# A change to a kernel

A Trainium2 kernel in raw Bass for eight cores. Each change is traced through the code before it is run; then its result is given, and at the end why.

## The inputs

From the reference program:

~~~python
D_MODEL = 1024
BATCH = 16
SEQ = 256
DEPTH = 2
DEC_BATCH = 8
DEC_SEQ = 1024
PAST_LEN = 512
GRID_W = 64
N_EVEN = (DEPTH + 1) // 2
N_ODD = DEPTH // 2
D_MIX = D_MODEL
D_FF = 4 * D_MODEL
EPS = 1e-6
GLA_HEADS = 4
GLA_DK_HEAD = (D_MODEL // 2) // GLA_HEADS
GLA_DV_HEAD = (3 * D_MODEL // 4) // GLA_HEADS
GLA_DK = GLA_HEADS * GLA_DK_HEAD
GLA_DV = GLA_HEADS * GLA_DV_HEAD
GLA_LOWRANK = 16
GLA_TAU = 16.0
GLA_CHUNK = 64
FNET_WIDTH = D_MIX - GLA_DV
FNET_GROUPS = 4
FNET_GROUP_DIM = FNET_WIDTH // FNET_GROUPS
EV_SIZES = (GLA_DK, GLA_DK, GLA_DV, GLA_DV, GLA_LOWRANK, GLA_LOWRANK, FNET_WIDTH)
EV_IN = sum(EV_SIZES)
GMLP_WIDTH = D_MIX // 2
GMLP_GROUPS = 4
GMLP_GROUP_DIM = GMLP_WIDTH // GMLP_GROUPS
GMLP_CHUNK = 128
CONV_WIDTH = D_MIX - GMLP_WIDTH
CONV_K = 3
OD_SIZES = (2 * GMLP_WIDTH, CONV_WIDTH, CONV_WIDTH, CONV_WIDTH)
OD_IN = sum(OD_SIZES)
N_MOD = 6
kernel_name = "hybrid_diffusion_gla_fnet_gmlp_shortconv_step"
def setup_inputs(seed: int = 0) -> dict:
    key = jax.random.key(seed)
    ks = iter(jax.random.split(key, 40))
    nrm = lambda shape, s: jax.random.normal(next(ks), shape, jnp.float32) * s
    D = D_MODEL
    st_shape = (DEC_BATCH, N_EVEN, GLA_HEADS, GLA_DK_HEAD, GLA_DV_HEAD)
    return {
        "x_prompt": nrm((BATCH, SEQ, D), 1.0),
        "x_sample": nrm((DEC_BATCH, DEC_SEQ, D), 1.0),
        "state_gla_fwd": nrm(st_shape, 0.5),
        "state_gla_bwd": nrm(st_shape, 0.5),
        "c": nrm((DEC_BATCH, D), 1.0),
        "c_ctx": nrm((D,), 1.0),
        "ada_w": nrm((DEPTH, D, N_MOD * D), 0.5 * D ** -0.5),
        "ada_b": nrm((DEPTH, N_MOD * D), 0.02),
        "norm_mix_g": 1.0 + nrm((DEPTH, D), 0.02),
        "norm_ffn_g": 1.0 + nrm((DEPTH, D), 0.02),
        "ffn_w1": nrm((DEPTH, D, D_FF), D ** -0.5),
        "ffn_w2": nrm((DEPTH, D_FF, D), D_FF ** -0.5),
        "ev_w_in": nrm((N_EVEN, D, EV_IN), D ** -0.5),
        "ev_w_out": nrm((N_EVEN, D_MIX, D), D_MIX ** -0.5),
        "gla_w2_f": nrm((N_EVEN, GLA_LOWRANK, GLA_DK), GLA_LOWRANK ** -0.5),
        "gla_b2_f": nrm((N_EVEN, GLA_DK), 0.5),
        "gla_w2_b": nrm((N_EVEN, GLA_LOWRANK, GLA_DK), GLA_LOWRANK ** -0.5),
        "gla_b2_b": nrm((N_EVEN, GLA_DK), 0.5),
        "gla_norm_g": 1.0 + nrm((N_EVEN, GLA_DV_HEAD), 0.02),
        "od_w_in": nrm((N_ODD, D, OD_IN), D ** -0.5),
        "od_w_out": nrm((N_ODD, D_MIX, D), D_MIX ** -0.5),
        "gmlp_ws": nrm((N_ODD, GMLP_GROUPS, GMLP_CHUNK, GMLP_CHUNK), GMLP_CHUNK ** -0.5),
        "gmlp_b": 1.0 + nrm((N_ODD, GMLP_GROUPS, GMLP_CHUNK), 0.02),
        "conv_w": nrm((N_ODD, CONV_K, CONV_WIDTH), CONV_K ** -0.5),
        "final_norm_g": 1.0 + nrm((D,), 0.02),
    }
~~~

## The kernel

This version passes the check below. Parts that the changes do not touch are left out, as marked.

~~~python
import contextlib
import numpy as np
import concourse.bass as bass
import concourse.mybir as mybir
from concourse.bass_utils import run_bass_kernel_spmd
F32 = mybir.dt.float32
BF16 = mybir.dt.bfloat16
AF = mybir.ActivationFunctionType
ALU = mybir.AluOpType
NCORES = 8
D = 1024
NSLOT = 3
T_ALL = 1536
NMB = 3
EPS = 1e-6
MO = (2, 0, 1)
XP = (2, 0, 1)
def _consts():
# ... lines 19 to 25 left out
    cb = np.zeros((128, CB_W2), np.float32)
# ... lines 27 to 56 left out
CB_ID, CB_TRI, CB_MASK, CB_CS, CB_W2, CB_WST, CB_N = 0, 128, 384, 640, 896, 1920, 2432
# ... lines 58 to 64 left out
        self.at = {k: (i + 1) * step for i, k in enumerate(order or [])}
    def done(self, key):
        self.count += self.step
        if self.fixed:
            assert self.at[key] == self.count, (key, self.at[key], self.count)
        else:
            assert key not in self.at, key
            self.at[key] = self.count
        return self.sem, self.step
# ... lines 74 to 78 left out
    def wait_ge(self, event, key):
        value = event.at[key]
        if self.passed.get(event, 0) >= value:
            return
        if self.due:
            self.engine.wait_ge(*self.due)
        self.passed[event] = value
        self.due = (event.sem, value)
# ... lines 87 to 95 left out
def build():
# ... lines 97 to 101 left out
    x_d = din("xT", [NMB, 128, 8, 512])
# ... lines 103 to 106 left out
    wst_d = din("wst", [128, 512])
# ... lines 108 to 123 left out
    with contextlib.ExitStack() as es:
        def sb(name, shape, dt=F32):
            return es.enter_context(nc.sbuf_tensor("sb_" + name, list(shape), dt))
        def event(name, order=None, step=1):
            return Event(nc, es, name, order, step)
# ... lines 129 to 132 left out
        B = sb("B", [128, 8256], BF16)
        hT = sb("hT", [128, 8, T_ALL], BF16)
        slots = [sb("slot%d" % i, [128, 8192], BF16) for i in range(NSLOT)]
        cb = sb("cb", [128, CB_N], BF16)
        SR = sb("SR", [128, 2, 2, 192])
        pp = sb("pp", [128, PP_N])
        onesb = sb("onesb", [128, 128], BF16)
        cst = sb("cst", [128, 2])
# ... lines 141 to 144 left out
        lnr = sb("lnr", [128, 512])
# ... lines 146 to 151 left out
        xT = [xall[:, XP[m]] for m in range(NMB)]
# ... lines 153 to 214 left out
        acc = [B[:, (3 + i) * 1024:(4 + i) * 1024].bitcast(F32) for i in range(3)]
# ... lines 216 to 218 left out
        in_slot = [[] for _ in range(NSLOT)]
# ... lines 220 to 247 left out
        for i, key in enumerate(late):
# ... lines 249 to 265 left out
        def step_of(h, d, g, jj):
            s, blk = loc(d, g)
            return h * 6 + SORD.index(s), (jj if d == 0 else 1 - jj), blk
# ... lines 269 to 283 left out
        EVO = [(m, oc) for m in MO for oc in range(8)]
        TR_AFTER = {(2, 7): (0, 1, 2, 3), (0, 2): (4,), (0, 3): (5,), (0, 4): (6,), (0, 5): (7,)}
        JORD = [4 * m + k for m in MO for k in range(4)]
        GM_AFTER = {(2, 1): 7, (2, 3): 8, (2, 5): 9, (2, 7): 10, (0, 1): 11}
        PARTS = (slice(0, 320), slice(320, 512))
# ... lines 289 to 296 stand in the diff
            else:
                SQ1 += [(n, m, b * 4 + o, 0) for b in range(2) for m in MO for o in range(4)]
        SQ1 += [(4, LASTB, 4 + o, 1) for o in range(4)]
        def direct(n, m, c):
            return n == 4 and c >= (4 if m == LASTB else 7)
        ADDS = [u for u in SQ1 if u[2] and not direct(*u[:3])]
        RING = [u for u in SQ1 if not direct(*u[:3])]
        sq_at = {u: i for i, u in enumerate(RING)}
        def last_add(n, m):
            return [u for u in ADDS if u[:2] == (n, m)][-1]
        SHARED = (4, 5, 6)
        FIN = [(m, c, 0) for m in MO for c in range(8)] + [(LASTB, c, 1) for c in range(8)]
        def shared(m, c):
            return m != MO[0] and c in SHARED
        def sq_tile(n, m, c, part):
            if direct(n, m, c):
                return hT[:, c - 4 if m == LASTB else 4 + MO.index(m), 0:512]
            return sqf[sq_at[n, m, c, part] % 3]
        def sum_tile(n, m):
            if (n, m) == (4, LASTB):
                return hT[:, 6, 0:512]
            return sums[(n * 3 + MO.index(m)) % 2]
        d_pp, d_cb, d_cbw, d_wst, d_gbs = (landing("d_" + nm, [nm]) for nm in ("pp", "cb", "cbw", "wst", "gbs"))
        d_x = {m: [landing("d_x%d_%d" % (m, i), ["x"]) for i in range(4 if m == 2 else 2)] for m in range(3)}
        d_x2 = {m: [landing("d_xb%d_%d" % (m, i), [m]) for i in range(2)] for m in range(3)}
        d_w = [landing("d_slot%d" % i, [nm for nm in in_slot[i] if W[nm][2] is not None and nm != "dft"]) for i in range(NSLOT)]
        d_dft = landing("d_dft", ["dft"])
        d_ck = [landing("d_ck%d" % c, ["ada", "rows"]) for c in range(8)]
# ... lines 325 to 331 stand in the diff
        H_ACT = [(n, m, c) for n in range(4) for m in MO for c in range(8) if not (n == 0 and m == 2)]
        a_h = event("a_h", H_ACT)
        a_sg = event("a_sg", [u for m in MO for u in ([("a", j) for j in range(4 * m, 4 * m + 4)] +
                                                      [("b", g) for g in (2 * m, 2 * m + 1)])])
        a_q = event("a_q", [u[1:] for u in FILL if u[0] == "q"])
# ... lines 337 to 348 left out
        v_set = event("v_set", range(5))
# ... lines 350 to 373 left out
        RES += [("f", 1, 1, LASTB, 4 + o, 1) for o in range(4)]
# ... lines 375 to 383 left out
        a_g = event("a_g", [u[1:] for u in SQ1 if u[0] == 4 and shared(*u[1:3])])
        p_sp = event("p_sp", [(G, n, blk) for G in GS for n in range(2) for blk in range(2)
                              if not (n == 0 and SORD[G % 6] >= 4)])
        p_ac = event("p_ac", ADDS)
        p_sx = event("p_sx", [(G, blk) for G in GS if SORD[G % 6] >= 4 for blk in range(2)])
        t_ck = event("t_ck")
        t_st, t_ada, t_lr, t_fin, t_sg, t_xcs, t_q, t_k, t_v, t_a, t_b, t_tr, t_u, t_sc, t_o = (
            event("t_" + nm) for nm in ("st", "ada", "lr", "fin", "sg", "xcs", "q", "k", "v", "a", "b", "tr", "u", "sc", "o"))
        t_og, t_dft, t_out, t_w1, t_w2, t_gbc, t_z, t_gu, t_gv, t_gm = (
            event("t_" + nm) for nm in ("og", "dft", "out", "w1", "w2", "gbc", "z", "gu", "gv", "gm"))
        PE, ACT, DVE, POOL, SP = (Queue(e) for e in (nc.tensor, nc.scalar, nc.vector, nc.gpsimd, nc.sync))
        psum = {}
        slot_end = {}
        class Banks:
# ... lines 398 to 400 left out
            def take(self, key, event_, done_key):
# ... lines 402 to 406 left out
                psum[key] = psf[bank]
                return psum[key]
        emptied = {}
        main, aux = Banks(range(6)), Banks((6, 7))
        def parts_of(l, hf, b, m):
            return 2 if (l, hf, b, m) == (1, 1, 1, LASTB) else 1
# ... lines 413 to 419 left out
        def x_done(m, c):
            return d_x[m][c // (2 if m == 2 else 4)], "x"
        def slot_of(name):
            return slots[W[name][0]]
        def loaded(name):
            return d_w[W[name][0]], name
        def tensor_program():
            mm = nc.tensor.matmul
            def stat0(m, c):
                if c == 0:
                    aux.take(("st", 0, m), a_ln, (0, m, 0))
                PE.wait_ge(a_sq, (0, m, c))
                i = SQ0.index((0, m, c)) % 8
                PE(mm(psum["st", 0, m][:], onesb[:], B[:, i * 512:(i + 1) * 512], start=c == 0, stop=c == 7)).then_inc(*t_st.done((0, m, c)))
            def stat(n, m, part=0):
                ps = aux.take(("st", n, m, part), a_ln, (n, m, part))
                cs = cols(n, m, 7, part)
                PE.wait_ge(p_ac, last_add(n, m))
                i = PE(mm(ps[:, cs], onesb[:], sum_tile(n, m)[:, cs], start=True, stop=n < 4))
                for c in range(8):
                    if direct(n, m, c):
                        PE.wait_ge(a_sq, (n, m, c, part))
                        i = PE(mm(ps[:, cs], onesb[:], sq_tile(n, m, c, part)[:, cs], start=False, stop=c == 7))
                i.then_inc(*t_st.done((n, m, part)))
            def ada(l, b):
# ... lines 445 to 448 left out
                PE.wait_ge(a_sc, 0)
                for oc in range(8):
                    for kc in range(8):
                        i = PE(mm(ps[:, oc * 2:oc * 2 + 2], w[:, kc, oc * 128:(oc + 1) * 128], scT[:, kc * 2:kc * 2 + 2],
# ... lines 453 to 455 left out
            def channels(out, w, col, ncol, n, m):
                for kc in range(8):
                    PE.wait_ge(*h_done(n, m, kc))
                    i = PE(mm(out, w[:, kc, col:col + ncol], hT[:, kc, msl(m)], start=kc == 0, stop=kc == 7))
                return i
            def tokens(out, w, col, ncol, n, j):
                for kc in range(8):
# ... lines 463 to 468 stand in the diff
            wE = slots[2][:, 0:6400].rearrange("p (k n) -> p k n", k=8)
            wC, wG = wE[:, :, 0:288], wE[:, :, 288:800]
            wGb = slots[0][:, 0:2048].rearrange("p (k n) -> p k n", k=8)
            FIRST = [("lr", 2), ("fin", 2, 0), ("fin", 2, 1), ("sg", 8), ("sg", 9), ("sg", 10)]
# ... lines 473 to 475 left out
            for kc in range(8):
                ps = aux.take(("ck", kc), v_pm, kc)
                w = slots[kc // 4][:, kc % 4 * 2048:(kc % 4 + 1) * 2048].rearrange("p (k n) -> p k n", k=8)
                PE.wait_ge(d_ck[kc], "rows")
                PE.wait_ge(a_sc, 0)
                for b in range(2):
                    for k in range(8):
# ... lines 483 to 488 stand in the diff
                    if u[0] == "lr":
                        i = PE(mm(ps[0:32, :], wC[:, kc, 0:32], h, start=kc == 0, stop=kc == 7))
                    elif u[0] == "fin":
                        i = PE(mm(ps[:], wC[:, kc, 32 + u[2] * 128:160 + u[2] * 128], h, start=kc == 0, stop=kc == 7))
                    else:
                        i = PE(mm(ps[:], hT[:, kc, tsl(u[1])], wG[:, kc, :], start=kc == 0, stop=kc == 7))
                    if kc == 7 and u[0] == "lr":
                        i.then_inc(*t_lr.done(2))
                    elif kc == 7 and u[0] == "fin":
# ... lines 498 to 513 stand in the diff
                    channels(ps[0:32, :], wC, 0, 32, 0, m).then_inc(*t_lr.done(m))
                for c2 in range(2):
                    unit += 1
                    next_unit()
                    if m != 2:
# ... lines 519 to 527 left out
                for j in xcs_of(m):
# ... lines 529 to 532 left out
                    PE.wait_ge(d_cb, "cb")
                    for c2 in range(2):
# ... lines 535 to 539 left out
                        i_ = PE(mm(ps[:, c2 * 256:(c2 + 1) * 256], lt, cs64, start=True, stop=True))
# ... lines 541 to 556 left out
            def fill(u):
                kind = u[0]
                if kind == "q":
                    _, h, m = u
                    ps = quick.take(u, a_q, (h, m))
                    channels(ps[:], head_weight(h), 0, 128, 0, m).then_inc(*t_q.done((h, m)))
                elif kind == "k":
                    _, h, m = u
                    ps = quick.take(u, v_k, (h, m))
                    channels(ps[:], head_weight(h), 128, 128, 0, m).then_inc(*t_k.done((h, m)))
                elif kind == "v":
                    _, h, g = u
# ... lines 569 to 575 left out
                elif kind == "gs":
                    _, sq_, c2 = u
                    d256 = slots[2][:, 7168:8192].rearrange("p (j k n) -> p j k n", j=2, k=2)
                    ps = quick.take(u, *((a_gs, sq_) if c2 else (v_gs, sq_)))
                    PE.wait_ge(v_xcs, 11)
                    for jj in range(2):
                        for k in range(2):
                            i = PE(mm(ps[:, 0:256], xcs[:, 8 + 2 * sq_ + jj, c2, k * 128:(k + 1) * 128], d256[:, jj, k, :],
# ... lines 584 to 586 left out
                elif kind == "gl":
                    c2 = u[1]
                    dv = slots[1][:].rearrange("p (k j t) -> p k j t", k=2, j=8)
                    for par in range(2):
# ... lines 591 to 593 left out
                        for jq in range(4):
                            for k in range(2):
                                i = PE(mm(ps[:], xcs[:, par * 4 + jq, c2, k * 128:(k + 1) * 128], dv[:, k, par * 4 + jq, :],
# ... lines 597 to 648 left out
            def scores(h, g):
                ps = quick.take(("sc", h, g), v_msk, (h, g))
                for jj in range(2):
                    for d in range(2):
                        s, blk = loc(d, g)
                        o = jj * 256 + d * 128
                        PE.wait_ge(v_qe, h * 6 + SORD.index(s))
# ... lines 656 to 658 left out
            def outputs(h, g):
                par = h % 2
                at = ats[P2.index((h, g)) % 2]
# ... lines 662 to 722 left out
            def ffn(l):
                n = 1 + 2 * l
                for hf in range(2):
# ... lines 726 to 738 left out
                    for b in range(2):
                        name = ("w2", l, hf, b)
                        w = v3(slot_of(name), 16, 512)
                        for mi, m in enumerate(MO):
                            for part in range(parts_of(l, hf, b, m)):
                                for o in range(4):
# ... lines 745 to 747 left out
                                    cs = cols(n + 1, m, b * 4 + o, part) if hf else slice(0, 512)
                                    ps = main.take(("w2",) + key, v_res, ("f",) + key)
                                    PE.wait_ge(*loaded(name))
                                    for kc in range(16):
                                        PE.wait_ge(v_sqr, (l, hf, kc // 8, m, kc % 8))
                                        i = PE(mm(ps[:, cs], w[:, kc, o * 128:(o + 1) * 128], aT[:, kc, msl(m)][:, cs],
# ... lines 754 to 758 left out
            def ffn_stats(l, p):
                n = 2 + 2 * l
                if p in ((17, 22) if l else (18, 22)):
                    stat(n, MO[(p - 17) // 4])
                if l and p == 26:
                    stat(n, MO[2])
            for e, (m, oc) in enumerate(EVO):
                if e in (12, 20):
                    stat(1, MO[(e - 12) // 8])
# ... lines 768 to 772 left out
            for mi, m in enumerate(MO):
                for oc in range(8):
                    if mi == 0 and oc == 5:
                        stat(2, MO[2])
# ... lines 777 to 792 left out
            def spatial(j):
                ps = main.take(("gm", j), v_ga, j)
                PE.wait_ge(a_v1, j)
                PE.wait_ge(d_wst, "wst")
                for g in range(4):
                    i = PE(mm(ps[:, g * 128:(g + 1) * 128], v1[:, j, g * 128:(g + 1) * 128], wsT(g), start=True, stop=True))
# ... lines 799 to 805 left out
            for e, (m, oc) in enumerate(EVO):
                if e in (12, 20):
                    stat(3, MO[(e - 12) // 8])
# ... lines 809 to 812 left out
            stat(4, MO[2], 1)
        tensor_program()
        def gpsimd_program():
            dma = nc.gpsimd.dma_start
            def load(name):
                slot, n, src = W[name]
                at = in_slot[slot].index(name)
                if at:
                    POOL.wait_ge(*slot_end[in_slot[slot][at - 1]])
                POOL(dma(out=slots[slot][:, 0:n], in_=src)).then_inc(*d_w[slot].done(name))
# ... lines 823 to 830 stand in the diff
                POOL(dma(out=slots[c // 4][:, c % 4 * 2048:(c % 4 + 1) * 2048], in_=adp_d[c])).then_inc(*d_ck[c].done("ada"))
                POOL(dma(out=slots[2][:, c * 800:(c + 1) * 800], in_=evE_d[c])).then_inc(*d_ck[c].done("rows"))
            load("evGb")
# ... lines 834 to 842 stand in the diff
                h, s = head_of(G)
                par = h % 2
                k = 0 if s < 4 else s - 3
                for n in range(2):
                    for blk, (d, g) in enumerate(blocks(s)):
# ... lines 848 to 850 left out
                        if s >= 4:
                            state = SC[:, d, :]
                            POOL.wait_ge(v_st, (G, 0, blk))
                        else:
                            state = SL[d][(2 * s + n) % 3]
                            if s == 0 and n == 0:
                                POOL.wait_ge(d_s0[d], h)
                            else:
                                G1, n1, b1 = step_of(h, d, g if n else (g - 1 if d == 0 else g + 1), 1 - (j % 2))
                                POOL.wait_ge(v_st, (G1, n1, b1))
                        if h >= 2:
                            POOL.wait_ge(t_o, (h - 2, g))
                        if s == 0 and n == 0:
                            POOL(nc.gpsimd.tensor_copy(spv[par][:, d, j, :], state)).then_inc(*p_sp.done((G, n, blk)))
                            continue
                        dec, ready = decay(G, n, blk, d)
                        POOL.wait_ge(a_eb, ready)
                        scaled(spv[par][:, d, j, :], state, dec).then_inc(*p_sp.done((G, n, blk)))
                        if s >= 4:
                            POOL.wait_ge(v_st, (G, 1, blk))
                            col = blk * 256 + (127 + 128 * n if d == 0 else 128 * (1 - n))
                            scaled(St[k][d], St[k][d], eb[G % 3][:, col:col + 1]).then_inc(*p_sx.done((G, blk)))
            for it in range(3, NG + 3):
                carried_states(it - 3)
                if it == 5:
                    load(("ada", 0, 3))
                elif it == 11:
# ... lines 878 to 907 stand in the diff
                nonlocal at
                while names[at] != name:
                    load(names[at])
                    at += 1
                load(name)
                at += 1
            load(names[0])
            load(names[2])
            add_all(1, slice(0, 22))
            load(names[1])
            at = 3
            add_all(1, slice(22, 24))
            loads_to(("w2", 0, 1, 1))
            add_all(2, slice(0, 11))
            loads_to("odH")
            add_all(2, slice(11, 22))
            loads_to("odUV")
            add_all(2, slice(22, 24))
            loads_to(("w1", 1, 0, 1))
            add_all(3, slice(0, 22))
            loads_to(("w2", 1, 0, 0))
            add_all(3, slice(22, 24))
            loads_to(("w2", 1, 1, 1))
            add_all(4, slice(0, 24))
            for m, c, part in FIN:
                if shared(m, c):
                    cs = cols(4, m, 7, part)
                    POOL.wait_ge(a_root, (4, m, part))
                    POOL.wait_ge(a_g, (m, c, part))
                    POOL(nc.gpsimd.tensor_tensor(out=xT[m][:, c, cs], in0=xT[m][:, c, cs], in1=rstd[:, cs],
                                                 op=ALU.mult)).then_inc(*p_y.done((m, c, part)))
        def decay(G, n, blk, d):
            h, s = head_of(G)
            if n == 0:
                G1 = G - 1
                b1 = [i for i, (dd, _) in enumerate(blocks(s - 1)) if dd == d][0]
                jj = 1 if d == 0 else 0
            else:
                G1, b1, jj = G, blk, (0 if d == 0 else 1)
            col = b1 * 256 + jj * 128 + (127 if d == 0 else 0)
            return eb[G1 % 3][:, col:col + 1], G1
# ... lines 949 to 954 stand in the diff
            def reload(m):
                for i in range(2):
                    SP(dma(out=xT[m][:, 4 * i:4 * i + 4, :], in_=x_d[m, :, 4 * i:4 * i + 4, :])).then_inc(*d_x2[m][i].done(m))
            for G in GS:
                h, s = head_of(G)
                if s == 4 and h == 2:
                    SP.wait_ge(*slot_end["evH01"])
                    SP(dma(out=slots[1][:].bitcast(F32), in_=dft_d)).then_inc(*d_dft.done("dft"))
                if s >= 4:
                    for blk, (d, g) in enumerate(blocks(s)):
                        SP.wait_ge(p_sx, (G, blk))
                        SP(dma(out=ns_d[d][s - 4, h], in_=St[s - 3][d])).then_inc(*d_ns[s - 4][d].done(h))
                if s == 3 and h < 3:
                    for blk, (d, g) in enumerate(blocks(s)):
                        SP.wait_ge(v_st, (G, 0, blk))
                        SP.wait_ge(p_sp, (G, 0, blk))
                    for d in range(2):
                        SP(dma(out=SL[d][0], in_=s0_d[d][h + 1])).then_inc(*d_s0[d].done(h + 1))
            SP.wait_ge(t_o, (2, 3))
            SP.wait_ge(p_sp, (17, 1, 1))
            reload(2)
            reload(0)
            SP.wait_ge(t_o, (3, 3))
            SP.wait_ge(p_sp, (23, 1, 1))
            reload(1)
            SP(dma(out=gbt, in_=gbs_d)).then_inc(*d_gbs.done("gbs"))
            def wait_y(m, chunks, part):
                for c in chunks:
                    SP.wait_ge(p_y if shared(m, c) else v_y, (m, c, part))
            for m in MO[:2]:
                for c in range(1, 8, 2):
                    wait_y(m, (c - 1, c), 0)
                    SP(dma(out=y_d[m, :, c - 1:c + 1, :], in_=xT[m][:, c - 1:c + 1, :])).then_inc(*d_y.done((m, c)))
            for part, cs in enumerate(PARTS):
                for c in (3, 7):
                    wait_y(LASTB, range(c - 3, c + 1), part)
                    SP(dma(out=y_d[LASTB, :, c - 3:c + 1, cs], in_=xT[LASTB][:, c - 3:c + 1, cs])).then_inc(*d_y.done((LASTB, c, part)))
            for k in range(2):
                for d in range(2):
                    SP.wait_ge(d_ns[k][d], 3)
            SP.wait_ge(d_y, (MO[2], 7, 1))
            SP.flush()
        def scalar_program():
            def act(out, in_, func, **kw):
                return ACT(nc.scalar.activation(out=out, in_=in_, func=func, **kw))
            def square0(m, c):
                i = SQ0.index((0, m, c))
                if i >= 8:
                    ACT.wait_ge(t_st, SQ0[i - 8])
                i %= 8
                act(B[:, i * 512:(i + 1) * 512], xT[m][:, c, :], AF.Square).then_inc(*a_sq.done((0, m, c)))
            def square(n, m, c, part=0):
                key = (n, m, c, part)
                cs = cols(*key)
                if not direct(n, m, c) and sq_at[key] >= 3:
                    n0, m0, c0, _ = RING[sq_at[key] - 3]
                    ACT.wait_ge(p_ac, (n0, m0, c0 or 1, 0))
                out = sq_tile(*key) if direct(n, m, c) else sq_tile(*key).bitcast(F32)
                act(out[:, cs], xT[m][:, c, cs], AF.Square).then_inc(*a_sq.done(key))
                if n == 4 and shared(m, c):
                    act(xT[m][:, c, cs], xT[m][:, c, cs], AF.Copy, scale=pp[:, PP_GFIN + c:PP_GFIN + c + 1]).then_inc(*a_g.done((m, c, part)))
# ... lines 1016 to 1022 stand in the diff
                    ACT.wait_ge(v_xh, (MO[i - 1], 7))
                elif n == 4 and m != MO[0]:
                    before = MO[MO.index(m) - 1]
                    ACT.wait_ge(v_y, (before, 7, 0))
                    if shared(before, SHARED[-1]):
# ... lines 1028 to 1034 stand in the diff
            def modulate(m, c):
                ACT.wait_ge(v_xh, (m, c))
                ACT.wait_ge(v_pg, c)
                act(hT[:, c, msl(m)], xT[m][:, c, :], AF.Identity, scale=gscT[0][:, 0, c, CI[m]:CI[m] + 1],
                    bias=modT[0][:, c, CI[m]:CI[m] + 1]).then_inc(*a_h.done((0, m, c)))
            def shift(n, m, c):
                l, wh = n // 2, n % 2
                ACT.wait_ge(v_nt, (n, m, c))
                act(hT[:, c, msl(m)], ntm[c % 2][:], AF.Identity,
# ... lines 1044 to 1053 stand in the diff
                square0(0, c)
# ... lines 1055 to 1063 stand in the diff
                        j = 4 * m + unit - 4
                        ACT.wait_ge(t_sg, ("a", j))
                        act(sg[:, j, 0:512], psum["sg", j][:], AF.Silu).then_inc(*a_sg.done(("a", j)))
                    elif unit >= 12:
                        g = 2 * m + unit - 12
                        ACT.wait_ge(t_sg, ("b", g))
                        act(sg[:, 2 * g:2 * g + 2, 512:768], psum["sgb", g][:].rearrange("p (j n) -> p j n", j=2),
# ... lines 1071 to 1077 stand in the diff
                        modulate(MO[i + 1], c)
            def fill(u):
                kind = u[0]
                if kind == "q":
                    _, h, m = u
# ... lines 1083 to 1085 left out
                    act(q_[h % 2][:, msl(m)], psum[u][:], AF.Copy, scale=128.0 ** -0.5).then_inc(*a_q.done((h, m)))
                elif kind == "v":
                    _, h, g = u
                    ACT.wait_ge(t_v, (h, g))
                    ACT(nc.scalar.copy(out=v_[h % 2][:, 2 * g:2 * g + 2, :],
                                       in_=psum[u][:, 0:384].rearrange("p (j n) -> p j n", j=2))).then_inc(*a_v.done((h, g)))
                elif kind == "gs" and u[2]:
                    ACT.wait_ge(t_dft, u)
                    ACT(nc.scalar.copy(out=hT[:, 7, 1024 + 256 * u[1]:1280 + 256 * u[1]],
                                       in_=psum[u][:, 0:256])).then_inc(*a_gs.done(u[1]))
                elif kind == "gl":
                    ACT.wait_ge(t_dft, ("gl", u[1], 0))
                    ACT(nc.scalar.copy(out=dtmp[u[1]], in_=psum["gl", u[1], 0][:])).then_inc(*a_gl.done(u[1]))
                elif kind == "tr":
                    out_transposes(u[1])
            def out_transposes(j):
                if j % 2:
                    ACT.wait_ge(t_og, j)
                    ACT(nc.scalar.copy(out=hT[:, 0:6, tsl(j)], in_=psum["tr", j][:].bitcast(BF16)[:, 0:768].rearrange(
                        "p (c t) -> p c t", c=6))).then_inc(*a_tr.done(j))
            def softplus(G):
                i = G % 2
                ACT.wait_ge(t_a, G)
                act(ntm[i][:], psum["a", G][:], AF.Exp, scale=-1.0).then_inc(*a_ea.done(G))
# ... lines 1110 to 1112 left out
                act(relu_t[i][:], ntm[i][:], AF.Ln, bias=cst[:, 1:2]).then_inc(*a_la.done(G))
            def decays(G):
# ... lines 1115 to 1123 left out
                act(eb[G % 3], psum["b", G][:], AF.Exp, scale=-1.0).then_inc(*a_eb.done(G))
                if G >= 2:
                    ACT.wait_ge(v_ke, G - 2)
                act(enb[G % 2], psum["b", G][:], AF.Exp).then_inc(*a_enb.done(G))
            def output_roots(h, g):
                c0 = h * 12 + 2 * g
                i = P2.index((h, g))
                ACT.wait_ge(t_o, (h, g))
                for jj in range(2):
# ... lines 1133 to 1136 left out
                    act(junk, psum["o", h, g][:, jj * 192:(jj + 1) * 192], AF.Square, scale=192.0 ** -0.5,
                        accum_out=ssq[:, c0 + jj:c0 + jj + 1]).then_inc(*a_ss.done(((h, g), jj)))
                ACT.wait_ge(a_ss, ((h, g), 1))
                act(lns[:, c0:c0 + 2], ssq[:, c0:c0 + 2], AF.Ln, bias=cst[:, 0:1]).then_inc(*a_l2.done((h, g)))
                ACT.wait_ge(a_l2, (h, g))
                act(rs_t[:, c0:c0 + 2], lns[:, c0:c0 + 2], AF.Exp, scale=-0.5).then_inc(*a_rs.done((h, g)))
# ... lines 1143 to 1153 left out
            def after_out(l, e):
                n = 1 + 2 * l
                if e < 24:
                    m, oc = EVO[e]
                    ACT.wait_ge(v_res, ("o", l, m, oc))
                    square(n, m, oc)
# ... lines 1160 to 1164 left out
            def ffn(l):
                n = 2 + 2 * l
                for hf in range(2):
                    for b in range(2):
                        for mi, m in enumerate(MO):
                            for oc in range(8):
                                e = 24 + mi * 8 + oc
                                key = (l, hf, b, m, oc)
                                i = W1G.index(key)
# ... lines 1174 to 1176 left out
                                act(relu_t[i % 2][:], psum[("w1", l, hf, b), m, oc][:], AF.Relu).then_inc(*a_relu.done(key))
# ... lines 1178 to 1181 left out
                    for p, (_, m, c, part) in enumerate([u for u in SQ1 if u[0] == n]):
# ... lines 1183 to 1188 left out
                        square(n, m, c, part)
# ... lines 1190 to 1194 left out
            for mi, m in enumerate(MO):
                for oc in range(8):
# ... lines 1197 to 1203 left out
                    if oc < 4:
                        ACT.wait_ge(t_gbc, (m, oc))
                        ACT(nc.scalar.copy(out=gbT[:, oc, msl(m)], in_=psum["gbc", m, oc][:])).then_inc(*a_gb.done((m, oc)))
            for oc in range(4):
                for m in MO:
                    ACT.wait_ge(t_gu, (oc, m))
                    act(uT[:, oc, msl(m)], psum["gu", oc, m][:], AF.Gelu_apprx_tanh).then_inc(*a_u.done((oc, m)))
            ACT.wait_ge(v_z, (3, MO[2]))
            for j in JORD:
                ACT.wait_ge(t_gv, j)
                act(v1[:, j, :], psum["gv", j][:], AF.Gelu_apprx_tanh).then_inc(*a_v1.done(j))
# ... lines 1215 to 1219 left out
        def vector_program():
# ... lines 1221 to 1226 left out
            def modulation(l, b):
# ... lines 1228 to 1230 left out
                tt(modT[l][:, b * 8:(b + 1) * 8, :], psum["ada", l, b][:, 0:16].rearrange("p (c k) -> p c k", k=2),
                   pp[:, a0:a0 + 8].unsqueeze(2).to_broadcast([128, 8, 2]), ALU.add).then_inc(*v_mod.done((l, b)))
                if b in (1, 4):
# ... lines 1234 to 1236 left out
                    stt(gscT[l][:, wh, :, :], modT[l][:, b * 8:(b + 1) * 8, :], 1.0,
                        pp[:, g0:g0 + 8].unsqueeze(2).to_broadcast([128, 8, 2]), ALU.add, ALU.mult).then_inc(*v_gsc.done((l, wh)))
            def unit_rms(m, c):
                DVE.wait_ge(a_root, (0, m, 0))
                DVE.wait_ge(*x_done(m, c))
                tt(xT[m][:, c, :], xT[m][:, c, :], rstd[:], ALU.mult).then_inc(*v_xh.done((m, c)))
            def scale(n, m, c):
# ... lines 1244 to 1249 left out
                else:
                    n0, m0, _ = NORMS[NORMS.index((n, m, 0)) - 1]
# ... lines 1252 to 1254 left out
                stt(ntm[c % 2][:], xT[m][:, c, :], gscT[l][:, wh, c, CI[m]:CI[m] + 1], rstd[:], ALU.mult,
                    ALU.mult).then_inc(*v_nt.done((n, m, c)))
            def x_final(n, m, c):
                l = (n - 1) // 2
                DVE.wait_ge(v_res, ("o", l, m, c) if n % 2 else ("f", l, 1, m, c))
            DVE(nc.vector.memset(onesb[:], 1.0 / 1024)).then_inc(*v_set.done(0))
            DVE(nc.vector.memset(cst[:, 0:1], EPS)).then_inc(*v_set.done(1))
            DVE(nc.vector.memset(cst[:, 1:2], 1.0)).then_inc(*v_set.done(2))
# ... lines 1263 to 1271 stand in the diff
                tt(sh_sc, psum["ck", c][:, 0:4].rearrange("p (b k) -> p b k", b=2),
                   pp[:, PP_ADAB + c:PP_ADAB + c + 9:8].unsqueeze(2).to_broadcast([128, 2, 2]), ALU.add).then_inc(*v_pm.done(c))
                DVE.wait_ge(v_pm, c)
                DVE(nc.vector.tensor_scalar(out=gscT[0][:, 0, c, :], in0=modT[0][:, 8 + c, :], scalar1=1.0,
                                            scalar2=pp[:, PP_GMIX + c:PP_GMIX + c + 1], op0=ALU.add,
                                            op1=ALU.mult)).then_inc(*v_pg.done(c))
                DVE.wait_ge(v_pg, c)
                DVE(nc.vector.tensor_scalar(out=hT[:, c, msl(2)], in0=xT[2][:, c, :], scalar1=gscT[0][:, 0, c, 0:1],
                                            scalar2=modT[0][:, c, 0:1], op0=ALU.mult,
# ... lines 1281 to 1287 stand in the diff
                        DVE.wait_ge(t_lr, m)
                        copy(lrT[0:32, msl(m)], psum["lr", m][0:32, :]).then_inc(*v_lr.done(m))
                    elif unit < 4:
                        DVE.wait_ge(t_fin, (m, unit - 2))
                        copy(finT[:, unit - 2, msl(m)], psum["fin", m, unit - 2][:]).then_inc(*v_fin.done((m, unit - 2)))
                    elif 8 <= unit < 12:
                        j = xcs_of(m)[unit - 8]
                        DVE.wait_ge(t_xcs, j)
                        copy(xcs[:, j, :, :], psum["xcs", j][:].rearrange("p (c n) -> p c n", c=2)).then_inc(*v_xcs.done(j))
                    for c in XH_AFTER[i].get(unit, ()):
                        unit_rms(MO[i + 1], c)
# ... lines 1299 to 1315 left out
            def key_copy(G):
# ... lines 1317 to 1319 left out
                copy(ktk[G % 2], psum["kt", G][:].bitcast(BF16)[:, 0:512]).then_inc(*v_kt.done(G))
            def state_steps(G):
                h, s = head_of(G)
                k = 0 if s < 4 else s - 3
                for n in range(1 if s == 3 else 2):
                    for blk, (d, g) in enumerate(blocks(s)):
                        u = psum["u", G, blk][:, n * 192:(n + 1) * 192]
# ... lines 1327 to 1337 left out
                        else:
                            p = 2 * s + n
                            src, dst = SL[d][p % 3], SL[d][(p + 1) % 3]
                            if s == 0 and n == 0:
                                DVE.wait_ge(d_s0[d], h)
                                tt(dst, src, u, ALU.add).then_inc(*v_st.done((G, n, blk)))
# ... lines 1344 to 1347 left out
                            if p >= 2:
                                q = p - 2
                                Gq = h * 6 + SORD.index(q // 2)
                                DVE.wait_ge(p_sp, (Gq, q % 2, [i for i, (dd, _) in enumerate(blocks(q // 2)) if dd == d][0]))
                        dec, ready = decay(G, n, blk, d)
                        DVE.wait_ge(a_eb, ready)
                        stt(dst, src, dec, u, ALU.mult, ALU.add).then_inc(*v_st.done((G, n, blk)))
            def mask(h, g):
                i = P2.index((h, g))
                a4 = att[i % 2][:].rearrange("p (j d t) -> p j d t", j=2, d=2)
                DVE.wait_ge(t_sc, (h, g))
                tt(att[i % 2][:].rearrange("p (j n) -> p j n", j=2), psum["sc", h, g][:].rearrange("p (j n) -> p j n", j=2),
# ... lines 1360 to 1363 left out
                tt(ats[i % 2][:].rearrange("p (j t) -> p j t", j=2), a4[:, :, 0, :], a4[:, :, 1, :],
                   ALU.add).then_inc(*v_att.done((h, g)))
            def gated(h, g):
                c0 = h * 12 + 2 * g
                DVE.wait_ge(a_rs, (h, g))
                for jj in range(2):
                    o = sg[:, 2 * g + jj, h * 192:(h + 1) * 192]
                    stt(o, psum["o", h, g][:, jj * 192:(jj + 1) * 192], rs_t[:, c0 + jj:c0 + jj + 1], o, ALU.mult,
                        ALU.mult).then_inc(*v_og.done(((h, g), jj)))
            def fill(u):
                kind = u[0]
                if kind == "k":
                    _, h, m = u
                    DVE.wait_ge(t_k, (h, m))
                    copy(k_[h % 2][:, msl(m)], psum[u][:]).then_inc(*v_k.done((h, m)))
                elif kind == "gs" and u[2] == 0:
                    DVE.wait_ge(t_dft, u)
                    copy(hT[:, 6, 1024 + 256 * u[1]:1280 + 256 * u[1]], psum[u][:, 0:256]).then_inc(*v_gs.done(u[1]))
                elif kind == "gl":
# ... lines 1383 to 1385 left out
                    for i, op in enumerate((ALU.add, ALU.subtract)):
                        tt(hT[:, 6 + c2, msl(i)], dtmp[c2], psum["gl", c2, 1][:], op).then_inc(*v_gl.done((c2, i)))
# ... lines 1388 to 1421 left out
            def residual(key, l, b, m, oc, ps, cs=slice(0, 512)):
                stt(xT[m][:, oc, cs], ps[:, cs], modT[l][:, b * 8 + oc, CI[m]:CI[m] + 1], xT[m][:, oc, cs], ALU.mult,
                    ALU.add).then_inc(*v_res.done(key))
# ... lines 1425 to 1472 left out
            def final(m, c, part=0):
# ... lines 1474 to 1476 left out
                cs = cols(4, m, 7, part)
# ... lines 1478 to 1486 left out
            for mi, m in enumerate(MO):
                for oc in range(8):
# ... lines 1489 to 1493 left out
                    if oc >= 4:
                        DVE.wait_ge(t_gbc, (m, oc))
                        copy(gcT[:, oc - 4, msl(m)], psum["gbc", m, oc][:]).then_inc(*v_gc.done((m, oc - 4)))
            def cw(oc, k):
                return pp[:, PP_CONV + oc * 3 + k:PP_CONV + oc * 3 + k + 1]
            for oc in range(4):
                z, ac = zs[oc % 2], accs[oc % 2]
                for m in MO:
                    DVE.wait_ge(t_z, (oc, m))
                    DVE.wait_ge(v_gc, (m, oc))
                    tt(z[:, msl(m)], psum["z", oc, m][:], gcT[:, oc, msl(m)], ALU.mult).then_inc(*v_z.done((oc, m)))
# ... lines 1505 to 1507 left out
                for a, b, rw in ((0, 1024, 64), (1024, 1536, 256)):
# ... lines 1509 to 1511 left out
                    stt(a3[:, :, 1:rw], z3[:, :, 0:rw - 1], cw(oc, 0), a3[:, :, 1:rw], ALU.mult, ALU.add).then_inc(*v_cv.done((oc, i + 1)))
                    DVE.wait_ge(v_cv, (oc, i + 1))
                    stt(a3[:, :, 0:rw - 1], z3[:, :, 1:rw], cw(oc, 2), a3[:, :, 0:rw - 1], ALU.mult, ALU.add).then_inc(*v_cv.done((oc, i + 2)))
# ... lines 1515 to 1518 left out
            def spatial(j):
# ... lines 1520 to 1522 left out
                tt(t[:], psum["gm", j][:], gbt, ALU.add).then_inc(*v_ga.done(j))
# ... lines 1524 to 1551 left out
def make_in_maps(inputs, consts):
# ... lines 1553 to 1569 left out
    wst = np.ascontiguousarray(f(inputs["gmlp_ws"])[0].transpose(2, 0, 1).reshape(128, 512))
# ... lines 1571 to 1616 left out
~~~

## The check

Each version is built for the chip and then run in the instruction-level simulator with its race detector on. The run must end, and the outputs must be finite and agree with the reference within bounds. A version can fail by a data race, a semaphore race, a deadlock, NaN or inf, wrong values, a read of memory that it has not written, or a refusal by the build. The simulator fills memory that was never written with NaN and refuses most reads of bytes that still belong to an earlier tile.

## Change 1, to the kernel above

~~~diff
--- before.py
+++ after.py
@@ -289,8 +289,8 @@
         LASTB = MO[2]
         def cols(n, m, c, part):
             return PARTS[part] if (n, m) == (4, LASTB) and c >= 4 else slice(0, 512)
-        SQ0 = [(0, m, c) for m in MO for c in range(8)]
-        SQ1 = []
+        SQ0 = [(0, m, c) for m in MO[:2] for c in range(8)]
+        SQ1 = [(0, LASTB, c, 0) for c in range(8)]
         for n in range(1, 5):
             if n % 2:
                 SQ1 += [(n, m, c, 0) for m, c in EVO]
@@ -325,7 +325,7 @@
         d_s0 = [landing("d_s0_%d" % d, range(4)) for d in range(2)]
         d_ns = [[landing("d_ns%d_%d" % (k, d), range(4)) for d in range(2)] for k in range(2)]
         d_y = landing("d_y")
-        a_sc = event("a_sc", [0])
+        a_sc, a_table = event("a_sc", [0]), event("a_table", [0])
         a_sq = event("a_sq", SQ0 + SQ1)
         NORMS = [(n, m, 0) for n in range(5) for m in MO] + [(4, LASTB, 1)]
         a_ln, a_root = event("a_ln", NORMS), event("a_root", NORMS)
@@ -463,6 +463,9 @@
                     PE.wait_ge(*h_done(n, j // 4, kc))
                     i = PE(mm(out, hT[:, kc, tsl(j)], w[:, kc, col:col + ncol], start=kc == 0, stop=kc == 7))
                 return i
+            def idle_matmuls(ps, n):
+                for _ in range(n):
+                    PE(mm(ps[:], onesb[:], slots[2][:, 7168:7680], start=True, stop=True))
             PE.wait_ge(v_set, 4)
             for c in range(8):
                 stat0(2, c)
@@ -483,6 +486,8 @@
                         i = PE(mm(ps[:, b * 2:b * 2 + 2], w[:, k, b * 128:(b + 1) * 128], scT[:, k * 2:k * 2 + 2],
                                   start=k == 0, stop=k == 7))
                 i.then_inc(*t_ck.done(kc))
+                if kc not in (0, 4):
+                    idle_matmuls(psum["ck", kc - 1], 5)
                 PE.wait_ge(v_h, (0, 2, kc))
                 for u in FIRST:
                     ps, h = psum[u], hT[:, kc, msl(2)]
@@ -498,16 +503,16 @@
                         i.then_inc(*t_fin.done(u[1:]))
                     elif kc == 7:
                         i.then_inc(*t_sg.done(("a", u[1])))
-                if kc == 4:
+                if kc == 3:
                     for c in range(8):
                         stat0(0, c)
             slot_end["adaP0"], slot_end["adaP1"] = (t_ck, 3), (t_ck, 7)
-            ST_BEFORE = ({}, {6: (0, 1), 7: (2, 3), 8: (4, 5), 9: (6, 7)}, {})
+            ST_BEFORE = ({}, {8: (0,)}, {})
             for i, m in enumerate(MO):
                 unit = 0
                 def next_unit():
                     for c in ST_BEFORE[i].get(unit, ()):
-                        stat0(MO[i + 1], c)
+                        stat(0, MO[i + 1])
                 unit = 1
                 if m != 2:
                     ps = main.take(("lr", m), v_lr, m)
@@ -823,8 +828,7 @@
             def load_x(m):
                 for i in range(2):
                     POOL(dma(out=xT[m][:, 4 * i:4 * i + 4, :], in_=x_d[m, :, 4 * i:4 * i + 4, :])).then_inc(*d_x[m][i].done("x"))
-            for i in range(4):
-                POOL(dma(out=xT[2][:, 2 * i:2 * i + 2, :], in_=x_d[2, :, 2 * i:2 * i + 2, :])).then_inc(*d_x[2][i].done("x"))
+            POOL.wait_ge(*x_done(2, 5))
             for c in range(8):
                 if c == 4:
                     load_x(0)
@@ -834,9 +838,34 @@
             load_x(1)
             load("evH01")
             POOL(dma(out=cb[0:64, CB_W2:CB_WST], in_=cbw_d)).then_inc(*d_cbw.done("cbw"))
+            def added(n, m, c, part):
+                key = (n, m, c, part)
+                cs = cols(*key)
+                a = acc[MO.index(m) if n else 0]
+                first = (n, m, 0, 0)
+                if c == 1:
+                    POOL.wait_ge(a_sq, first)
+                    before = sq_tile(*first).bitcast(F32)
+                else:
+                    POOL.wait_ge(p_ac, (n, m, c - 1, 0))
+                    before = a
+                out = a
+                if key == last_add(n, m):
+                    out = sum_tile(n, m)
+                    at = NORMS.index((n, m, 0))
+                    if NORMS[at - 2][0] and (n, m) != (4, LASTB):
+                        POOL.wait_ge(t_st, NORMS[at - 2])
+                POOL.wait_ge(a_sq, key)
+                POOL(nc.gpsimd.tensor_tensor(out=out[:, cs], in0=before[:, cs], in1=sq_tile(*key).bitcast(F32)[:, cs],
+                                             op=ALU.add)).then_inc(*p_ac.done(key))
+            def add_all(n, ps):
+                for u in [u for u in SQ1 if u[0] == n][ps]:
+                    if u in ADDS:
+                        added(*u)
+            POOL(dma(out=cb[:, CB_WST:CB_N], in_=wst_d)).then_inc(*d_wst.done("wst"))
+            add_all(0, slice(0, 8))
             load("evH23")
             load(("ada", 0, 2))
-            POOL(dma(out=cb[:, CB_WST:CB_N], in_=wst_d)).then_inc(*d_wst.done("wst"))
             def scaled(out, state, dec):
                 return POOL(nc.gpsimd.tensor_scalar(out=out, in0=state, scalar1=dec, scalar2=None, op0=ALU.mult))
             def carried_states(G):
@@ -878,30 +907,6 @@
                     load(("ada", 0, 4))
                 elif it == 17:
                     load("evO")
-            def added(n, m, c, part):
-                key = (n, m, c, part)
-                cs = cols(*key)
-                a = acc[MO.index(m)]
-                first = (n, m, 0, 0)
-                if c == 1:
-                    POOL.wait_ge(a_sq, first)
-                    before = sq_tile(*first).bitcast(F32)
-                else:
-                    POOL.wait_ge(p_ac, (n, m, c - 1, 0))
-                    before = a
-                out = a
-                if key == last_add(n, m):
-                    out = sum_tile(n, m)
-                    at = NORMS.index((n, m, 0))
-                    if NORMS[at - 2][0] and (n, m) != (4, LASTB):
-                        POOL.wait_ge(t_st, NORMS[at - 2])
-                POOL.wait_ge(a_sq, key)
-                POOL(nc.gpsimd.tensor_tensor(out=out[:, cs], in0=before[:, cs], in1=sq_tile(*key).bitcast(F32)[:, cs],
-                                             op=ALU.add)).then_inc(*p_ac.done(key))
-            def add_all(n, ps):
-                for u in [u for u in SQ1 if u[0] == n][ps]:
-                    if u in ADDS:
-                        added(*u)
             names = [name for name, n, src in DENSE]
             at = 0
             def loads_to(name):
@@ -949,6 +954,8 @@
         def sync_program():
             dma = nc.sync.dma_start
             SP(dma(out=pp[:], in_=pp_d)).then_inc(*d_pp.done("pp"))
+            for i in range(4):
+                SP(dma(out=xT[2][:, 2 * i:2 * i + 2, :], in_=x_d[2, :, 2 * i:2 * i + 2, :])).then_inc(*d_x[2][i].done("x"))
             SP(dma(out=cb[:, 0:CB_W2].bitcast(F32), in_=cbc_d)).then_inc(*d_cb.done("cb"))
             for d in range(2):
                 SP(dma(out=SL[d][0], in_=s0_d[d][0])).then_inc(*d_s0[d].done(0))
@@ -1016,7 +1023,7 @@
             def root(n, m, part=0):
                 cs = cols(n, m, 7, part)
                 i = NORMS.index((n, m, part))
-                ACT.wait_ge(t_st, (n, m, part if n else 7))
+                ACT.wait_ge(t_st, (n, m, part if n or m == LASTB else 7))
                 if (n, m) == (1, MO[0]):
                     ACT.wait_ge(v_ke, NG - 1)
                 elif i and n == 0:
@@ -1028,7 +1035,7 @@
                         ACT.wait_ge(p_y, (before, SHARED[-1], 0))
                 elif i:
                     ACT.wait_ge(v_nt, (*NORMS[i - 1][:2], 7))
-                ps = psum["st", 0, m] if n == 0 else psum["st", n, m, part]
+                ps = psum["st", 0, m] if n == 0 and m != LASTB else psum["st", n, m, part]
                 act(lnr[:, cs], ps[:, cs], AF.Ln, bias=cst[:, 0:1]).then_inc(*a_ln.done((n, m, part)))
                 ACT.wait_ge(a_ln, (n, m, part))
                 act(rstd[:, cs], lnr[:, cs], AF.Exp, scale=-0.5).then_inc(*a_root.done((n, m, part)))
@@ -1044,10 +1051,13 @@
                     bias=modT[l][:, wh * 24 + c, CI[m]:CI[m] + 1]).then_inc(*a_h.done((n, m, c)))
             ACT.wait_ge(d_pp, "pp")
             act(scT[:], pp[:, PP_COND:PP_COND + 16], AF.Silu).then_inc(*a_sc.done(0))
+            ACT.wait_ge(v_set, 2)
+            act(lnr[:, 0:1], cst[:, 1:2], AF.Ln).then_inc(*a_table.done(0))
             for c in range(8):
                 ACT.wait_ge(*x_done(2, c))
                 square0(2, c)
             ACT.wait_ge(v_set, 4)
+            ACT.wait_ge(a_table, 0)
             root(0, 2)
             for c in range(8):
                 ACT.wait_ge(*x_done(0, c))
@@ -1055,9 +1065,9 @@
             root(0, 0)
             for c in range(8):
                 modulate(0, c)
-            AFTER = ({}, {4: (0, 1), 5: (2, 3), 6: (4, 5), 7: (6, 7)}, {})
-            ROOT_AFTER = (None, 8, None)
-            MOD_AFTER = ({}, {9: (0, 1), 10: (2, 3), 11: (4, 5, 6, 7)}, {})
+            AFTER = ({}, {1: (0, 1), 2: (2, 3), 3: (4, 5), 4: (6, 7)}, {})
+            ROOT_AFTER = (None, 7, None)
+            MOD_AFTER = ({}, {7: range(8)}, {})
             for i, m in enumerate(MO):
                 for unit in range(1, 14):
                     if 4 <= unit < 8:
@@ -1071,7 +1081,9 @@
                             AF.Silu).then_inc(*a_sg.done(("b", g)))
                     for c in AFTER[i].get(unit, ()):
                         ACT.wait_ge(*x_done(MO[i + 1], c))
-                        square0(MO[i + 1], c)
+                        if c == 0:
+                            ACT.wait_ge(t_st, SQ0[-1])
+                        square(0, MO[i + 1], c)
                     if unit == ROOT_AFTER[i]:
                         root(0, MO[i + 1])
                     for c in MOD_AFTER[i].get(unit, ()):
@@ -1263,9 +1275,10 @@
             DVE(nc.vector.memset(lrT[32:64, :], 0.0)).then_inc(*v_set.done(3))
             DVE.wait_ge(v_set, 3)
             DVE(nc.vector.memset(lrT[32:33, :], 1.0)).then_inc(*v_set.done(4))
+            unit_rms(2, 0)
             for c in range(8):
-                unit_rms(2, c)
-            for c in range(8):
+                for c0 in ((1,), (2,), (3, 4), (5, 6), (7,), (), (), ())[c]:
+                    unit_rms(2, c0)
                 sh_sc = modT[0][:, c:c + 9:8, :]
                 DVE.wait_ge(t_ck, c)
                 DVE.wait_ge(d_pp, "pp")
@@ -1281,7 +1294,7 @@
                                             op1=ALU.add)).then_inc(*v_h.done((0, 2, c)))
                 for c0 in {5: range(4), 6: range(4, 8)}.get(c, ()):
                     unit_rms(0, c0)
-            XH_AFTER = ({}, {9: (0, 1), 10: (2, 3), 11: (4, 5, 6, 7)}, {})
+            XH_AFTER = ({}, {7: (0, 1, 2), 8: (3,), 9: (4,), 10: (5,), 11: (6, 7)}, {})
             for i, m in enumerate(MO):
                 for unit in range(1, 14):
                     if unit == 1:
~~~

### Trace

1. Hunks, in order.
 - `SQ0` drops to 16 entries; `SQ1` gains `(0, LASTB, c, 0)` for c 0..7, so block 1's first norm uses the ring and Pool sums.
 - `a_table` is new, with one increment.
 - `idle_matmuls` is new. It writes a `ck` PSUM tile from `onesb` and `slots[2][:, 7168:7680]`.
 - It is called 5 times over for every `kc` except 0 and 4, into `psum["ck", kc - 1]`.
 - `stat0(0, c)` moves from `kc == 4` to `kc == 3`; `ST_BEFORE` becomes one `stat` at unit 8.
 - The four `xT[2]` loads move from Pool to SP; Pool waits `x_done(2, 5)` instead.
 - `added`/`add_all` move up, with `acc[0]` for n = 0; the `wst` load and `add_all(0, slice(0, 8))` precede `load("evH23")`.
 - `root` keys change for (0, LASTB); ACT adds an `Ln` on `lnr[:, 0:1]`; `AFTER`, `ROOT_AFTER`, `MOD_AFTER`, `XH_AFTER` and the `unit_rms` interleave change.

2. `SQ0` by hand: MO = (2, 0, 1), so entries 0..7 are block 2 and 8..15 block 0. `square0(0, c)` has i = 8 + c and waits `t_st` of `SQ0[c]`, the reader of the same eighth of `B`. That reuse is closed. For LASTB = 1, the first `square(0, 1, 0)` follows `ACT.wait_ge(t_st, SQ0[-1])`, so every `stat0` has read `B` before the ring or `acc[0]` (`B[:, 3072:4096]`) is written.

3. Ring for n = 0: `RING` starts with (0,1,0..7). At c = 3, `sq_at` is 3 and the wait names `p_ac` (0,1,1); c = 7 waits (0,1,4). Pool's c = 1 reads squares 0 and 1, and each later add waits `p_ac` of its predecessor. The last writes `sums[(0+2) % 2] = sums[0]`. Can (1,0), which also maps to `sums[(3+1) % 2] = sums[0]`, overwrite it early? `NORMS[2][0]` is 0, so no `t_st` wait is emitted. However, its squares wait `v_res` of layer-0 output matmuls, issued on PE long after `stat(0, 1)`. The Trainium skill's tensor engine page says matmuls complete in program order, so the read is over.

4. PSUM of the idle matmuls. `aux` is banks 6 and 7, and assuming takes alternate: st(0,2)=6, ck0=7, ck1=6, ck2=7, ck3=6, st(0,0)=7, ck4=6, ck5=7, ck6=6, ck7=7. At kc = 1 the target is bank 7 (ck0), not the current ck1. At kc = 4 the target would be bank 6, the current ck4, which is the excluded trip. At kc = 7 it is bank 6 (ck6).
 Could DVE still be reading ck(kc-1)? The previous trip executed `PE.wait_ge(v_h, (0, 2, kc - 1))`, and DVE's `v_h` comes after `v_pm` of that chunk through its waits on `v_pm` and `v_pg`. No collision with that read remains, and the next user of the bank opens with `start`.

5. SBUF operand of the idle matmuls: who writes `slots[2][:, 7168:7680]` before kc = 1? The only wait ahead is for `d_ck[kc]`, whose "rows" part writes `slots[2][:, c * 800:(c + 1) * 800]`; at c = 7 that ends at column 6400. The "ada" part goes to `slots[c // 4]`, slots 0 and 1. `load("evGb")` is read by PE at `slots[0][:, 0:2048]`. SP's opening DMAs fill `pp`, `xT[2]`, `cb` and `SL`.
 DVE's five `v_set` memsets are `onesb`, two columns of `cst`, and `lrT` twice; `v_set` has exactly five increments, so no sixth memset of that event clears the slot. ACT's opening is `scT`, the `lnr` column and `B`.

6. When does that range get data? `d256 = slots[2][:, 7168:8192]` is used by the later `gs` fills. The `W` table is left out, so the exact load cannot be quoted. Any whole-slot load into slot 2 through `load` must follow the first occupant's `slot_end` if it is not itself first, and `load("evH23")` now stands after `add_all(0, ...)`, which itself needs ACT's squares in block 0's units. `load("evH01")` lies in slot 1, per `slot_end["evH01"]` followed by the dft write to `slots[1]`. Thus no printed write reaches columns 7168:7680 before the first idle matmul, and PE has no wait that could order one.

7. Does the discarded result make the read harmless? `psum["ck", kc - 1]` is never evacuated again, and the later `start` overwrites it, so outputs would be unaffected. The read itself still happens: 128 partitions of 512 bf16 values nobody wrote, NaN in the simulator, multiplied by `onesb`. The check lists a read of unwritten memory as a failure on its own.

8. Remaining orders. `a_table`: `cst[:, 1:2]` is covered by `v_set` 2, and `root(0, 2)` waits `a_table` before reusing `lnr`. The first wait of Pool on SP's x loads has no back edge.
 At unit 7 of block 0, ACT's `root(0, 1)` needs PE's `stat` at unit 8. PE reaches it before xcs, and its `p_ac` comes from squares done after units 1..4. DVE's `unit_rms(1, 0)` after unit 7 needs that root; ACT's eight `modulate` calls need DVE through unit 11, whose xcs matmuls do not need ACT's units 12 and 13. No cycle shows. The interleaved `unit_rms` gives block 2's chunk 7 at c = 4, before the block-0 trips at c = 5 and 6, so `v_h` and `rstd` keep their order.

9. The sums, ring, banks and schedule hold on the printed lines. The one certain fault is the moving operand of `idle_matmuls`, read at kc = 1 on every schedule before anything fills columns 7168:7680. The expected failure is the unwritten read itself; a report phrased as NaN on the way is the nearest alternative. A left-out early writer of the slot tail is the only route to a pass.

Verdict before the run: it reads memory that it has not written, or goes out of bounds (chance of passing: 8 in 100).

### Result

The version read memory that it had not written, or went out of bounds.

~~~text
RuntimeError: Attempt to read data for sbuf tensor sb_slot2 (id: 12) accessed memory that's uninitialized
~~~

## Trying a fix

Step 5 of the trace already found this fault. The uninitialized read of `sb_slot2` is the moving operand `slots[2][:, 7168:7680]` in `idle_matmuls`. A repair needs initialised columns: PE's `d_ck[0]` wait already covers `slots[2][:, 0:512]`, so no wait or fill is added.

~~~diff
--- before.py
+++ after.py
@@ -466,5 +466,5 @@
             def idle_matmuls(ps, n):
                 for _ in range(n):
-                    PE(mm(ps[:], onesb[:], slots[2][:, 7168:7680], start=True, stop=True))
+                    PE(mm(ps[:], onesb[:], slots[2][:, 0:512], start=True, stop=True))
             PE.wait_ge(v_set, 4)
             for c in range(8):
~~~

Columns 0:512 lie inside chunk 0's 800 columns, which PE has waited for at kc = 0. They stay in place for the later `wC` and `wG` matmuls, so a refill of slot 2 should follow the idle reads too. No count, space or PSUM target changes. The remaining risk is a fault the early stop hid, above all the new use of `acc[0]` and the ring in `B` against left-out users, or the moved schedule. Chance of passing: 84 in 100.

The patched version passed the check.

The run confirms that the first 512 columns of slot 2 are written before the idle matmuls read them, and it reports no fault in the moved sums, ring or schedule, which no run tested alone; the patched version was not run on a chip. The patch cures the fault for the check: it adds no wait, keeps all idle matmuls and gives up nothing of the change. No other printed place needs mending.

## Why change 1 failed

The rule comes from the stated check: a matmul may not read memory that was never written, even where the product is discarded. Before the change, PE's printed reads of slot 2 in this loop were `wC` and `wG`, within the 800 columns per chunk that the "rows" DMAs fill. Each of those reads had `PE.wait_ge(d_ck[kc], "rows")` ahead of it, and none of them reached past column 6400, so the unfilled tail was left alone.

On a chip. Only the checker objects to this; by the code and the pages no harm to the result on a chip follows (not run).

The trace in hindsight. Steps 5 and 6 decided it. Step 1 is loosely false: "called 5 times over" should be one call with n = 5 for each of `kc` 1, 2, 3, 5, 6 and 7, so six calls and 30 matmuls. Step 5's "The only wait ahead is for `d_ck[kc]`" is also false as worded: PE has by then waited for `v_set`, `a_sq`, `a_ln`, `a_sc` and `v_h` too, but none of these follows a printed write to the columns read, so the conclusion stands. Step 2's "eighth of `B`" is one of eight 512-column pieces in the first 4096 of the 8256 columns of `B`. The other recounted numbers hold: 16 entries, `sums[0]` twice, ring waits on adds 1 and 4, and 512 columns.

Step 4 assumed the alternating banks, since `Banks` is left out; step 6 lacked `W`. The message settles step 6's doubt about an early writer of the slot tail. The patched version keeps the idle PSUM targets, the ring, the sums and the unit order, so the check objects to none of them.

To carry over. When filler matmuls are added to a kernel, compare the columns of their operand with the writes landed before the first call, even if the result is discarded; a slot only partly filled by its first occupant serves only in the columns already filled.
